# A change to a kernel

A Trainium2 kernel in Tile. Each change is traced through the code before it is run; then its result is given, and at the end why.

## The inputs

From the reference program:

~~~python
D_MODEL = 1024
BATCH = 1
SEQ = 1024
DEPTH = 1
DEC_BATCH = 8
DEC_SEQ = 16
PAST_LEN = 1024
CHUNK = 64
N_PAST_CHUNKS = 8
BAND = (N_PAST_CHUNKS + 1) * CHUNK
HEAD_DIM = 64
ATT_W = D_MODEL // 2
N_HEADS = ATT_W // HEAD_DIM
CONV_CH = D_MODEL - ATT_W
N_CONV_GROUPS = CONV_CH // HEAD_DIM
MIX_W = ATT_W + CONV_CH
PROJ_W = 3 * ATT_W + 3 * CONV_CH
CONV_W = 3
REL_CLIP = 128
D_FF = ((8 * D_MODEL // 3 + 127) // 128) * 128
EPS = 1e-6
NEG_INF = -1e30
SCALE = HEAD_DIM ** -0.5
kernel_name = "hybrid_streaming_encoder_step"
_first_inputs = setup_inputs
_narrow_inputs = setup_inputs
~~~

The reference program's inputs, by name, type and shape:

~~~text
x_prompt: float32 [1, 1024, 1024]
x_sample: float32 [8, 16, 1024]
cache_attn_k: float32 [1, 8, 512, 8, 64]
cache_attn_v: float32 [1, 8, 512, 8, 64]
state_mix_conv: float32 [1, 8, 2, 512]
state_ffn_conv: float32 [1, 8, 2, 5632]
ln1: float32 [1, 1024]
w_in: float32 [1, 1024, 3072]
rel_table: float32 [1, 8, 257]
conv_w: float32 [1, 3, 512]
attn_g: float32 [1, 512]
conv_g: float32 [1, 512]
w_out: float32 [1, 1024, 1024]
ln2: float32 [1, 1024]
w_up: float32 [1, 1024, 5632]
fconv_w: float32 [1, 3, 5632]
fconv_b: float32 [1, 5632]
w_down: float32 [1, 2816, 1024]
final_norm: float32 [1024]
~~~

## The kernel

This version passes the check below. Lines that stand in the diff are not repeated here, as marked.

~~~python
# ... lines 1 to 4 stand in the diff
from concourse import mybir
from concourse._compat import with_exitstack
F32 = mybir.dt.float32
R32 = mybir.dt.float32r
AF = mybir.ActivationFunctionType
ALU = mybir.AluOpType
P = 128
D = 1024
KT = 8
NB = 3
BT = 384
TOK = 1152
SEQ = 1024
NS = 8
TS = 16
NF = 22
PAIRS = 4
PAST = 512
NK = PAST + TS
EXT = 2 + SEQ + NS * (TS + 2)
# ... lines 25 to 31 stand in the diff
    smp = t[:, 2 + SEQ :].rearrange("p (s w) -> p s w", w=TS + 2)
    return [((0, 256), t[:, 2 + 768 : 2 + SEQ]), ((256, 384), smp[:, :, 2 : TS + 2])]
def conv_parts(t, b):
    if b < 2:
        return [((0, BT), t[:, b * BT : (b + 1) * BT])]
    smp = t[:, 2 + SEQ : 2 + SEQ + NS * (TS + 2)].rearrange("p (s w) -> p s w", w=TS + 2)
    return [((0, 256), t[:, 768:SEQ]), ((256, 384), smp[:, :, 0:TS])]
def like(ap, ref):
    if len(ref.shape) == 3:
        return ap.rearrange("p (s t) -> p s t", t=TS)
    return ap
@with_exitstack
def body(ctx: ExitStack, tc: tile.TileContext, A: dict):
    nc = tc.nc
    PSUM = bass.MemoryType.PSUM
# ... lines 47 to 53 stand in the diff
    cst = cp.tile([P, C_END], F32, name="cst")
    vecs = cp.tile([P, 36], F32, name="vecs")
    cw = cp.tile([P, 4, 3], F32, name="cw")
    chist = cp.tile([P, 4, NS, 2], F32, name="chist")
    cpst = cp.tile([P, 4, 2], F32, name="cpst")
    fw = cp.tile([P, 2 * NF, 4], F32, name="fw")
    RB = cp.tile([P, TOK], F32, name="RB")
# ... lines 61 to 67 stand in the diff
    smask = cst[:, C_SM : C_SM + 4]
    ln1, ln2, fing = vecs[:, 0:8], vecs[:, 8:16], vecs[:, 16:24]
    again, cgain = vecs[:, 24:28], vecs[:, 28:32]
    def bank(name):
        return pa.tile([P, 512], F32, tag="a", name=name)
    def load_w(src, wh=None, wl=None):
        wr = wp.tile([P, 1024], F32, tag="wr", name="wr")
        sync.dma_start(wr, src)
        if wh is None:
            wh = wp.tile([P, 1024], R32, tag="wh", name="wh")
            wl = wp.tile([P, 1024], R32, tag="wl", name="wl")
        act.activation(wh, wr, AF.Copy)
        vec.tensor_tensor(wl, wr, wh.bitcast(F32), ALU.subtract)
        return wh, wl
    def mm3(ps, lh, ll, rh, rl, start, stop):
        pe.matmul(ps, lh, rh, start=start, stop=False)
        pe.matmul(ps, lh, rl, start=False, stop=False)
        pe.matmul(ps, ll, rh, start=False, stop=stop)
    def unit(w, H, L, b, order=range(KT)):
        wh, wl = w
        ps = bank("pu")[:, :BT]
        for n, k in enumerate(order):
            ks = slice(k * P, (k + 1) * P)
            bs = slice(b * BT, (b + 1) * BT)
# ... lines 92 to 155 stand in the diff
                sq = small("gsq")
                act.activation(sq, src[:, b * BT : (b + 1) * BT], AF.Square)
                pe.matmul(st[32 * b : 32 * b + 32, :BT], ind, sq, start=True, stop=True)
            ve = small("gve")
# ... lines 160 to 167 stand in the diff
                ex = bank("pe")[:, :BT]
                rs = slice(32 * b, 32 * b + 32)
                pe.matmul(ex, selr[rs], yh[rs], start=True, stop=False)
# ... lines 171 to 223 stand in the diff
            sync.dma_start(bt, A["tab"][h])
            pool.memset(bt[0:64, 576:640], NEG)
            pool.memset(bt[64:128, 0:64], NEG)
            return bt
        def softmax(S, bias, n, halves):
            SC = p2.tile([P, 640], F32, tag="P", name="SC", bufs=5)
            nm = p2.tile([P, 1], F32, tag="nm", name="nm", bufs=4)
            l = p2.tile([P, 1], F32, tag="l", name="l", bufs=4)
            if halves:
                m = n // 2
                src = S.rearrange("p (a c) -> p a c", a=2)[:, :, :m]
                dst = SC[:, :n].rearrange("p (a c) -> p a c", a=2)
                bias = bias.rearrange("p (a c) -> p a c", a=2)
            else:
                src, dst = S[:, :n], SC[:, :n]
            vec.tensor_tensor_reduce(
                out=dst, in0=src, in1=bias, scale=-1.0, scalar=3e38, op0=ALU.add, op1=ALU.min, accum_out=nm
            )
# ... lines 242 to 252 stand in the diff
                ks = slice(kt0 * P + off, kt0 * P + off + w)
                pe.matmul(S[:, dst : dst + w], q, KH[:, ks], start=True, stop=False)
# ... lines 255 to 281 stand in the diff
                for s in range(2):
                    sync.dma_start(kc[:, s, :PAST], A["kc"][g, 4 * j + 2 * q + s])
                    t0 = (4 * j + 2 * q + s) * TS
                    pool.tensor_copy(kc[:, s, PAST:], NKt[:, g, t0 : t0 + TS])
                vc = p2.tile([P, 2, 4, P], F32, tag="k4", name="VC", bufs=6)
                for s in range(2):
                    sync.dma_start(vc[:, s], A["vc"][g, 4 * j + 2 * q + s])
                KC.append(kc)
                VC.append(vc)
            qb = QB[j]
            for hd in range(2):
                rs = slice(64 * hd, 64 * hd + 64)
                pool.tensor_copy(
# ... lines 295 to 301 stand in the diff
                        S[32 * s : 32 * s + 32, 512 * hf : 512 * hf + 264],
                        qb[:, s],
                        KC[s // 2][:, s % 2, 264 * hf : 264 * hf + 264],
                        start=True,
# ... lines 306 to 319 stand in the diff
                for s in range(4):
                    pe.matmul(
                        O[32 * s : 32 * s + 32, :P],
                        PT[:, c * P + 32 * s : c * P + 32 * s + 32],
                        VC[s // 2][:, s % 2, c],
                        start=c == 0,
                        stop=False,
                    )
            pe.matmul(O[:, :P], PT[:, 512:640], VS[:, g * P : (g + 1) * P], start=False, stop=True)
            om = p2.tile([P, P], F32, tag="om", name="om")
            vec.scalar_tensor_tensor(om, O[:, :P], l, hmask, ALU.mult, ALU.mult)
# ... lines 331 to 336 stand in the diff
            for b in range(NB):
# ... lines 338 to 343 stand in the diff
            smp = ext[:, 2 + SEQ :].rearrange("p (s w) -> p s w", w=TS + 2)
            pool.tensor_copy(smp[:, :, 0:2], chist[:, j])
            for b in range(NB):
                ps = unit(wu, xh, xl, b)
                bs = slice(b * BT, (b + 1) * BT)
                hu = small("hu")
# ... lines 350 to 355 stand in the diff
            act.activation(cv[:, :CV], ext[:, 0:CV], AF.Copy, scale=cw[:, j, 0:1])
# ... lines 357 to 385 stand in the diff
                for hd in range(2):
# ... lines 387 to 399 stand in the diff
    def bank(name):
        flip[0] ^= 1
        return (pa if flip[0] else pb).tile([P, 512], F32, tag="a", name=name)
# ... lines 403 to 418 stand in the diff
        return ML[k // 4][:, k % 4]
    def h2h(k):
        return H2H[k // 4][:, k % 4]
    def h2l(k):
        return H2L[k // 4][:, k % 4]
    sqa = big3("sqa")
    for c in range(KT):
        w = load_w(A["wout"][c])
        x2 = big3("x2")
        sync.dma_start(x2[:, :TOK].rearrange("p (b t) -> p b t", b=NB), A["x"][:, :, c].rearrange("b p t -> p b t"))
        for b in range(NB):
            ps = unit(w, mh, ml, b)
            bs = slice(b * BT, (b + 1) * BT)
            vec.tensor_tensor(x2[:, bs], ps, x2[:, bs], ALU.add)
        pool.dma_start(x2d[c], x2[:, :TOK])
        act.activation(h2h(c), x2[:, :TOK], AF.Copy, scale=ln2[:, c : c + 1])
        vec.scalar_tensor_tensor(
            h2l(c), x2[:, :TOK], ln2[:, c : c + 1], h2h(c).bitcast(F32), ALU.mult, ALU.subtract
        )
        if c == 0:
            act.activation(sqa[:, :TOK], x2[:, :TOK], AF.Square)
        else:
# ... lines 441 to 461 stand in the diff
    fhist = p3.tile([P, 2 * NF, NS, 2], F32, tag="fhist", name="fhist")
    fpst = p3.tile([P, 2 * NF, 2], F32, tag="fpst", name="fpst")
    sync.dma_start(fhist, A["fhist"])
    U0, U1 = (hp.tile([P, 4 * TOK], R32, tag="H", name=f"U{i}") for i in range(2))
    AHL = [u.rearrange("p (a t) -> p a t", a=2) for u in (U0[:, : 2 * TOK], U0[:, 2 * TOK :], U1[:, : 2 * TOK])]
    W1 = p3.tile([P, 2048], R32, name="W1")
    WD = [(u[:, o : o + 1024], u[:, o + 1024 : o + 2048]) for u, o in ((U1, 2 * TOK), (W1, 0))]
    def up_tile(n):
        w = load_w(A["wup"][n])
        ext = big3("fe")
        pool.memset(ext[:, 0:2], 0.0)
        smp = ext[:, 2 + SEQ :].rearrange("p (s w) -> p s w", w=TS + 2)
        pool.tensor_copy(smp[:, :, 0:2], fhist[:, n])
        for b in range(NB):
            ps = unit(w, h2h, h2l, b)
            for (lo, hi), dst in ext_parts(ext, b):
                vec.tensor_tensor(dst, like(ps[:, lo:hi], dst), like(RB[:, b * BT + lo : b * BT + hi], dst), ALU.mult)
        pool.tensor_copy(fpst[:, n], ext[:, SEQ : SEQ + 2])
        pool.tensor_copy(fhist[:, n], smp[:, :, TS : TS + 2])
        cv = big3("fc")
        act.activation(cv[:, :CV], ext[:, 0:CV], AF.Identity, scale=fw[:, n, 0:1], bias=fw[:, n, 3:4])
        for i in (1, 2):
            vec.scalar_tensor_tensor(cv[:, :CV], ext[:, i : i + CV], fw[:, n, i : i + 1], cv[:, :CV], ALU.mult, ALU.add)
        return cv
    def act_tile(f, dst):
        ga = up_tile(f)
        act.activation(ga[:, :CV], ga[:, :CV], AF.Silu)
        va = up_tile(NF + f)
        m = va
        vec.tensor_tensor(m[:, :SEQ], ga[:, :SEQ], va[:, :SEQ], ALU.mult)
        gs, vs = (
            t[:, 2 + SEQ : 2 + SEQ + NS * (TS + 2)].rearrange("p (s w) -> p s w", w=TS + 2)[:, :, 0:TS] for t in (ga, va)
        )
        ms = ga[:, 0:P]
        vec.tensor_tensor(ms.rearrange("p (s t) -> p s t", t=TS), gs, vs, ALU.mult)
        for src, o, n in ((m, 0, SEQ), (ms, SEQ, P)):
            act.activation(dst[:, 0, o : o + n], src[:, :n], AF.Copy)
            vec.tensor_tensor(dst[:, 1, o : o + n], src[:, :n], dst[:, 0, o : o + n].bitcast(F32), ALU.subtract)
    def down(fs, dst, wd, border=False):
        units = [(c, b) for c in range(KT) for b in range(NB)]
        if border:
            units = [(c, b) for b in range(NB) for c in range(KT)]
        for c, b in units:
            ps = bank("pd")[:, :BT]
            bs = slice(b * BT, (b + 1) * BT)
            for n, (a, w) in enumerate(zip(dst, wd)):
                cs = slice(c * P, (c + 1) * P)
                mm3(ps, w[0][:, cs], w[1][:, cs], a[:, 0, bs], a[:, 1, bs], n == 0, n == len(dst) - 1)
            av = ACC[c // 4][:, c % 4, bs]
            vec.tensor_tensor(av, ps, av, ALU.add)
    prev = None
    for ch in range(NF // 2):
        fs = (2 * ch, 2 * ch + 1)
        dst = [AHL[f % 3] for f in fs]
        for n, f in enumerate(fs):
            act_tile(f, dst[n])
            if n == 0 and prev is not None:
# ... lines 519 to 546 stand in the diff
    i = {k: np.asarray(v) for k, v in inputs.items()}
    f32 = np.float32
    xs = np.concatenate([i["x_prompt"][0], i["x_sample"].reshape(NS * TS, D)], axis=0)
    cols = np.concatenate([np.arange(0, 1024), np.arange(1536, 3072)])
    def col_tiles(w):
        return w.reshape(KT, P, -1, P).transpose(2, 1, 0, 3).reshape(-1, P, KT * P)
# ... lines 553 to 559 stand in the diff
        cst[32 * b, C_SEL : C_SEL + 64] = 1.0
        cst[32 * b + 16, C_SEL + 64 : C_SEL + P] = 1.0
    cst[:, C_HM : C_HM + P] = (r[:, None] // 16 % 2) == (r[None, :] // 64)
    cst[:, C_ST : C_ST + 64] = (r[:, None] // 32 * 16 + r[:, None] % 16) == np.arange(64)[None, :]
    cst[:, C_SM : C_SM + 4] = (r[:, None] // 32) == np.arange(4)[None, :]
    def feat(v):
        return v.reshape(-1, P).T
    vecs = np.concatenate(
        [feat(i["ln1"]), feat(i["ln2"]), feat(i["final_norm"]), feat(i["attn_g"]), feat(i["conv_g"]), np.zeros((P, 4), f32)],
        axis=1,
    )
    tab = i["rel_table"][0]
    tab = tab[:, np.minimum(P + PAST + r[:, None] - np.arange(640)[None, :], 2 * P)]
    wv = i["w_in"][0][:, 1024:1536].reshape(2, 4, P, 2, 256).transpose(3, 0, 2, 1, 4).reshape(2, 2, P, 1024)
    kc = i["cache_attn_k"][0].reshape(NS, PAST, PAIRS, P).transpose(2, 0, 3, 1)
    vc = i["cache_attn_v"][0].reshape(NS, 4, P, PAIRS, P).transpose(3, 0, 2, 1, 4)
    ins = {
        "x": xs.reshape(NB, BT, KT, P).transpose(0, 3, 2, 1),
        "win": col_tiles(i["w_in"][0][:, cols]),
        "wv": wv,
        "wout": col_tiles(i["w_out"][0]),
        "wup": col_tiles(i["w_up"][0]),
        "wdn": i["w_down"][0].reshape(NF, P, D),
        "kc": kc,
        "vc": vc,
        "chist": i["state_mix_conv"][0].reshape(NS, 2, 4, P).transpose(3, 2, 0, 1),
        "fhist": i["state_ffn_conv"][0].reshape(NS, 2, 2 * NF, P).transpose(3, 2, 0, 1),
        "vecs": vecs,
        "cw": i["conv_w"][0].reshape(3, 4, P).transpose(2, 1, 0),
        "fw": np.concatenate([i["fconv_w"][0], i["fconv_b"]], axis=0).reshape(4, 2 * NF, P).transpose(2, 1, 0),
        "tab": tab,
        "cst": cst,
    }
    outs = {
        "y": (NB, P, KT, BT),
        "kout": (PAIRS, P, 640),
        "vout": (P, 5, 512),
        "cpout": (P, 4, 2),
        "csout": (P, 4, NS, 2),
        "fpout": (P, 2 * NF, 2),
        "fsout": (P, 2 * NF, NS, 2),
    }
    ins = {k: np.ascontiguousarray(v) for k, v in ins.items()}
    nc = bacc.Bacc("TRN2", target_bir_lowering=False, num_devices=1)
    A = {}
    for k, v in ins.items():
        A[k] = nc.dram_tensor("in_" + k, v.shape, mybir.dt.from_np(v.dtype), kind="ExternalInput").ap()
    for k, s in outs.items():
        A[k] = nc.dram_tensor("out_" + k, s, F32, kind="ExternalOutput").ap()
    with tile.TileContext(nc) as tc:
        body(tc, A)
    res = run_bass_kernel_spmd(nc, [{"in_" + k: v for k, v in ins.items()}], core_ids=[0]).results[0]
    o = {k: np.asarray(res["out_" + k]) for k in outs}
    y = o["y"].transpose(0, 3, 2, 1).reshape(TOK, D)
    kk = o["kout"].transpose(2, 0, 1).reshape(640, 8, 64)
    vv = o["vout"].transpose(1, 0, 2).reshape(640, 8, 64)
    cs = o["csout"].transpose(2, 3, 1, 0).reshape(NS, 2, 512)
    fs = o["fsout"].transpose(2, 3, 1, 0).reshape(NS, 2, 2 * NF * P)
    c = np.ascontiguousarray
    return (
        c(y[:SEQ][None]),
        c(y[SEQ:].reshape(NS, TS, D)),
        c(kk[None, None, :512]),
        c(vv[None, None, :512]),
        c(o["cpout"].transpose(2, 1, 0).reshape(1, 1, 2, 512)),
        c(o["fpout"].transpose(2, 1, 0).reshape(1, 1, 2, 2 * NF * P)),
        c(kk[512:].reshape(1, NS, TS, 8, 64)),
        c(vv[512:].reshape(1, NS, TS, 8, 64)),
        c(cs[None]),
        c(fs[None]),
    )
~~~

## The check

Each version is built for the chip and then run in the instruction-level simulator with its race detector on. The run must end, and the outputs must be finite and agree with the reference within bounds. A version can fail by a data race, a semaphore race, a deadlock, NaN or inf, wrong values, a read of memory that it has not written, or a refusal by the build. The simulator fills memory that was never written with NaN and refuses most reads of bytes that still belong to an earlier tile. Tile gives a tile its slot at its first write; tiles of one tag take their slots in the order in which the code first writes them, while other ready work may be reordered; a deadlock over slots is found when the kernel is built.

## Change 1, to the kernel above

~~~diff
--- before.py
+++ after.py
@@ -1,4 +1,6 @@
+from collections import deque
 from contextlib import ExitStack
+from itertools import islice
 import numpy as np
 import concourse.bass as bass
 import concourse.tile as tile
@@ -25,7 +27,7 @@
 CV = EXT - 2
 EPS = 1e-6
 NEG = -1e30
-C_ID, C_ONE, C_IND, C_SEL, C_HM, C_ST, C_SM, C_END = 0, 128, 256, 288, 416, 544, 608, 612
+C_ID, C_ONE, C_IND, C_SEL, C_HM, C_ST, C_SM, C_SC, C_END = 0, 128, 129, 161, 289, 417, 481, 485, 486
 def ext_parts(t, b):
     if b < 2:
         return [((0, BT), t[:, 2 + b * BT : 2 + (b + 1) * BT])]
@@ -47,7 +49,7 @@
     act, vec, pool, pe, sync = nc.scalar, nc.vector, nc.gpsimd, nc.tensor, nc.sync
     cp = ctx.enter_context(tc.tile_pool(name="cp", bufs=1))
     wp = ctx.enter_context(tc.tile_pool(name="wp", bufs=2))
-    hp = ctx.enter_context(tc.tile_pool(name="hp", bufs=6))
+    hp = ctx.enter_context(tc.tile_pool(name="hp", bufs=5))
     pa = ctx.enter_context(tc.tile_pool(name="pa", bufs=4, space=PSUM))
     dp = ctx.enter_context(tc.tile_pool(name="dp", bufs=1, space=bass.MemoryType.DRAM))
     x2d = [dp.tile([P, TOK], F32, name=f"x2d{c}", tag=f"x2d{c}") for c in range(KT)]
@@ -61,7 +63,8 @@
     RT = cp.tile([P, 9], F32, name="RT")
     selr = cp.tile([P, P], R32, name="selr")
     ident = cst[:, C_ID : C_ID + P]
-    ones = cst[:, C_ONE : C_ONE + P]
+    selc = cst[:, C_SC : C_SC + 1]
+    allone = cp.tile([P, P], F32, name="allone")
     ind = cst[:, C_IND : C_IND + 32]
     hmask = cst[:, C_HM : C_HM + P]
     selt = cst[:, C_ST : C_ST + 64]
@@ -92,64 +95,72 @@
             mm3(ps, wh[:, ks], wl[:, ks], H(k)[:, bs], L(k)[:, bs], n == 0, n == KT - 1)
         return ps
     def rsqrt(tp, ve, out, npart=P, tag="h", width=BT, bufs=4):
-        r = tp.tile([P, width], F32, tag=tag, name="rsr", bufs=bufs)[:npart]
-        t = tp.tile([P, width], F32, tag=tag, name="rst", bufs=bufs)[:npart]
+        r = tp.tile([P, width], F32, tag=tag, name="rsr", bufs=bufs)[:npart, : ve.shape[1]]
+        t = tp.tile([P, width], F32, tag=tag, name="rst", bufs=bufs)[:npart, : ve.shape[1]]
         act.activation(r, ve, AF.Sqrt)
         vec.reciprocal(r, r)
         vec.tensor_tensor(t, r, r, ALU.mult)
         vec.scalar_tensor_tensor(t, t, -0.5, ve, ALU.mult, ALU.mult)
         vec.scalar_tensor_tensor(out, t, 1.5, r, ALU.add, ALU.mult)
-    def token_rstd(tp, s1, out, tag="h"):
-        ps = bank("pr")[:, :BT]
-        pe.matmul(ps, ones, s1, start=True, stop=True)
-        ve = tp.tile([P, BT], F32, tag=tag, name="rve", bufs=4)
-        vec.tensor_scalar(ve, ps, EPS, None, ALU.add)
-        rsqrt(tp, ve, out, tag=tag)
-    def sum8(sq):
-        vec.tensor_tensor(sq[:, 0:4], sq[:, 0:4], sq[:, 4:8], ALU.add)
-        vec.tensor_tensor(sq[:, 0:2], sq[:, 0:2], sq[:, 2:4], ALU.add)
-        vec.tensor_tensor(sq[:, 0], sq[:, 0], sq[:, 1], ALU.add)
-        return sq[:, 0]
+    def rstd_of(tp, rows, weight, rt, bank):
+        n = len(rows)
+        ps = bank("rs")
+        for t, row in enumerate(rows):
+            pe.matmul(ps[:, t : t + 1], row, weight, start=True, stop=True)
+        ve = tp.tile([P, 9], F32, tag="rv", name="ve", bufs=4)[:, :n]
+        vec.tensor_scalar(ve, ps[:, :n], EPS, None, ALU.add)
+        rsqrt(tp, ve, rt, tag="rv", width=9, bufs=4)
+        for lo in range(0, n, 3):
+            ps = bank("rb")
+            for t in range(lo, lo + 3):
+                d = tp.tile([P, P], F32, tag="rd", name="rd", bufs=2)
+                vec.tensor_scalar(d, allone, rt[:, t : t + 1], None, ALU.mult)
+                pe.matmul(ps[:, (t - lo) * P : (t - lo + 1) * P], d, ident, start=True, stop=True)
+            yield lo // 3, ps[:, :BT]
+    def block_rstd(tp, part, sq, rt, bank):
+        st = bank("st")
+        for k in range(KT):
+            c = slice(32 * (k % 4), 32 * (k % 4) + 32)
+            pe.matmul(st[c, :BT], allone[:, :32], sq(k), start=k < 4, stop=k >= 4)
+        act.activation(part, st[:, :BT], AF.Copy)
+        rows = [part[:, t * P : (t + 1) * P] for t in range(3)]
+        ((_, ps),) = rstd_of(tp, rows, selc, rt, bank)
+        return ps
     XH = [hp.tile([P, 4, TOK], R32, tag="H", name=f"XH{i}") for i in range(2)]
     XL = [hp.tile([P, 4, TOK], R32, tag="H", name=f"XL{i}") for i in range(2)]
     def xh(k):
         return XH[k // 4][:, k % 4]
     def xl(k):
         return XL[k // 4][:, k % 4]
-    with tc.tile_pool(name="p1", bufs=2) as p1:
-        for b in range(NB):
-            xr = p1.tile([P, KT, BT], F32, tag="xr", name="xr")
-            for q in range(2):
-                sync.dma_start(xr[:, 4 * q : 4 * q + 4], A["x"][b, :, 4 * q : 4 * q + 4])
-                if b == 0 and q == 0:
-                    pool.dma_start(vecs, A["vecs"])
-                    pool.dma_start(cst, A["cst"])
-            bs = slice(b * BT, (b + 1) * BT)
-            for k in range(KT):
-                act.activation(xh(k)[:, bs], xr[:, k], AF.Copy, scale=ln1[:, k : k + 1])
-                vec.scalar_tensor_tensor(
-                    xl(k)[:, bs], xr[:, k], ln1[:, k : k + 1], xh(k)[:, bs].bitcast(F32), ALU.mult, ALU.subtract
-                )
-            sq = p1.tile([P, KT, BT], F32, tag="sq", name="sq", bufs=1)
-            act.activation(sq, xr, AF.Square)
-            token_rstd(p1, sum8(sq), RB[:, bs])
-        pool.dma_start(cw, A["cw"])
-        pool.dma_start(chist, A["chist"])
-        pool.dma_start(fw, A["fw"])
-        ps = bank("prt")
-        for tt in range(9):
-            pe.matmul(ps[:, tt : tt + 1], RB[:, tt * P : (tt + 1) * P], ident[:, 0:1], start=True, stop=True)
-        vec.tensor_copy(RT, ps[:, :9])
-        vec.tensor_copy(selr, cst[:, C_SEL : C_SEL + P])
-    VF = hp.tile([P, 9, 512], F32, tag="H", name="VF")
     AR = hp.tile([P, 4, TOK], F32, tag="H", name="AR")
     with ExitStack() as s2:
         p2 = s2.enter_context(tc.tile_pool(name="p2", bufs=1))
-        pst = s2.enter_context(tc.tile_pool(name="pst", bufs=2, space=PSUM))
+        pst = s2.enter_context(tc.tile_pool(name="pst", bufs=1, space=PSUM))
         def big(dt=F32, name="t"):
             return p2.tile([P, EXT], dt, tag="t", name=name, bufs=3)
-        def small(name):
-            return p2.tile([P, BT], F32, tag="h", name=name, bufs=4)
+        def small(name, dt=F32):
+            return p2.tile([P, BT], dt, tag="h", name=name, bufs=4)
+        def half(name):
+            return p2.tile([P, 9 * 256], F32, tag="V2", name=name, bufs=2)
+        def load_x(b, late=()):
+            xr = [p2.tile([P, 2, BT], F32, tag="k4", name="xr", bufs=6) for _ in range(4)]
+            for q in range(4):
+                sync.dma_start(xr[q], A["x"][b, :, 2 * q : 2 * q + 2])
+                for f in late[q : q + 1]:
+                    f()
+            return xr
+        def split_x(b, xr):
+            bs = slice(b * BT, (b + 1) * BT)
+            for k in range(KT):
+                v = xr[k // 2][:, k % 2]
+                act.activation(xh(k)[:, bs], v, AF.Copy, scale=ln1[:, k : k + 1])
+                vec.scalar_tensor_tensor(
+                    xl(k)[:, bs], v, ln1[:, k : k + 1], xh(k)[:, bs].bitcast(F32), ALU.mult, ALU.subtract
+                )
+            for q in range(4):
+                act.activation(xr[q], xr[q], AF.Square)
+            ps = block_rstd(p2, small("rp"), lambda k: xr[k // 2][:, k % 2], RT[:, 3 * b : 3 * b + 3], bank)
+            vec.tensor_copy(RB[:, bs], ps)
         def group_norm(src, gain):
             st = bank("pg")
             for b in range(NB):
@@ -160,8 +171,7 @@
             vec.tensor_scalar(ve[:96], st[:96, :BT], EPS, None, ALU.add)
             y = small("gy")
             rsqrt(p2, ve[:96], y[:96], 96)
-            yh = p2.tile([P, BT], R32, tag="h", name="yh", bufs=4)
-            yl = p2.tile([P, BT], R32, tag="h", name="yl", bufs=4)
+            yh, yl = small("yh", R32), small("yl", R32)
             act.activation(yh[:96], y[:96], AF.Copy)
             vec.tensor_tensor(yl[:96], y[:96], yh[:96].bitcast(F32), ALU.subtract)
             for b in range(NB):
@@ -171,53 +181,69 @@
                 pe.matmul(ex, selr[rs], yl[rs], start=False, stop=True)
                 v = src[:, b * BT : (b + 1) * BT]
                 vec.scalar_tensor_tensor(v, v, gain, ex, ALU.mult, ALU.mult)
+        VH = {}
+        def v_tile(hf, w, tt):
+            ps = bank("pv")[:, :256]
+            for k in range(KT):
+                wh, wl = w[k // 4]
+                ks = slice((k % 4) * 256, (k % 4 + 1) * 256)
+                xs = slice(tt * P, (tt + 1) * P)
+                pe.matmul(ps, xh(k)[:, xs], wh[:, ks], start=k == 0, stop=False)
+                pe.matmul(ps, xl(k)[:, xs], wh[:, ks], start=False, stop=False)
+                pe.matmul(ps, xh(k)[:, xs], wl[:, ks], start=False, stop=k == KT - 1)
+            act.activation(VH[hf][:, tt * 256 : (tt + 1) * 256], ps, AF.Copy, scale=RT[:, tt : tt + 1])
+        def v_done(hf):
+            v = VH[hf].rearrange("p (t c) -> p t c", t=9)
+            pool.dma_start(A["vout"][:, :, hf * 256 : (hf + 1) * 256], v[:, 4:9])
+            pool.tensor_copy(VS[:, hf * 256 : (hf + 1) * 256], v[:, 8])
         def v_half(hf):
             w = [load_w(A["wv"][hf, q]) for q in range(2)]
+            VH[hf] = half(f"VH{hf}")
             for tt in range(9):
-                ps = bank("pv")[:, :256]
-                for k in range(KT):
-                    wh, wl = w[k // 4]
-                    ks = slice((k % 4) * 256, (k % 4 + 1) * 256)
-                    xs = slice(tt * P, (tt + 1) * P)
-                    pe.matmul(ps, xh(k)[:, xs], wh[:, ks], start=k == 0, stop=False)
-                    pe.matmul(ps, xl(k)[:, xs], wh[:, ks], start=False, stop=False)
-                    pe.matmul(ps, xh(k)[:, xs], wl[:, ks], start=False, stop=k == KT - 1)
-                act.activation(VF[:, tt, hf * 256 : (hf + 1) * 256], ps, AF.Copy, scale=RT[:, tt : tt + 1])
+                v_tile(hf, w, tt)
+                yield
+            v_done(hf)
         NQ = p2.tile([P, PAIRS, P], F32, name="NQ")
         NKt = p2.tile([P, PAIRS, P], F32, name="NKt")
         VS = p2.tile([P, 512], F32, name="VS")
         QB = [p2.tile([P, 4, 32], F32, name=f"QB{j}") for j in range(2)]
         NP = [p2.tile([P, NS, TS], F32, name=f"NP{j}") for j in range(2)]
-        for j in range(2):
-            pool.memset(QB[j], 0.0)
-            pool.memset(NP[j], 0.0)
+        QK = {}
+        def q_block(w, QF, b):
+            ps = unit(w, xh, xl, b)
+            bs = slice(b * BT, (b + 1) * BT)
+            vec.scalar_tensor_tensor(QF[:, bs], ps, 0.125, RB[:, bs], ALU.mult, ALU.mult)
+        def k_block(w, KF, b):
+            ps = unit(w, xh, xl, b)
+            bs = slice(b * BT, (b + 1) * BT)
+            vec.tensor_tensor(KF[:, bs], ps, RB[:, bs], ALU.mult)
+        def qk_done(g, QF, KF):
+            pool.dma_start(A["kout"][g], KF[:, 512:TOK])
+            pool.tensor_copy(NQ[:, g], QF[:, SEQ:TOK])
+            pool.tensor_copy(NKt[:, g], KF[:, SEQ:TOK])
+            QK[g] = QF, KF
         def project_qk(g):
             wq = load_w(A["win"][g])
             QF = big(name="QF")
             for b in range(NB):
-                ps = unit(wq, xh, xl, b)
-                bs = slice(b * BT, (b + 1) * BT)
-                vec.scalar_tensor_tensor(QF[:, bs], ps, 0.125, RB[:, bs], ALU.mult, ALU.mult)
+                q_block(wq, QF, b)
+                yield
             wk = load_w(A["win"][4 + g])
             KF = big(name="KF")
             for b in range(NB):
-                ps = unit(wk, xh, xl, b)
-                bs = slice(b * BT, (b + 1) * BT)
-                vec.tensor_tensor(KF[:, bs], ps, RB[:, bs], ALU.mult)
-            pool.dma_start(A["kout"][g], KF[:, 512:TOK])
-            pool.tensor_copy(NQ[:, g], QF[:, SEQ:TOK])
-            pool.tensor_copy(NKt[:, g], KF[:, SEQ:TOK])
-            return QF, KF
+                k_block(wk, KF, b)
+                yield
+            qk_done(g, QF, KF)
         def stacks(QF, KF, hd):
             own = slice(64 * hd, 64 * hd + 64)
             oth = slice(64 - 64 * hd, 128 - 64 * hd)
             QS, KH, KL = (p2.tile([P, SEQ], R32, tag="k4", name=n, bufs=6) for n in ("QS", "KH", "KL"))
+            act.activation(KH[own], KF[own, :SEQ], AF.Copy)
+            sync.dma_start(KH[oth].bitcast(F32), KH[own].bitcast(F32))
+            vec.tensor_tensor(KL[own], KF[own, :SEQ], KH[own].bitcast(F32), ALU.subtract)
+            sync.dma_start(KL[oth].bitcast(F32), KL[own].bitcast(F32))
             act.activation(QS[own], QF[own, :SEQ], AF.Copy)
             vec.tensor_tensor(QS[oth], QF[own, :SEQ], QS[own].bitcast(F32), ALU.subtract)
-            act.activation(KH[own], KF[own, :SEQ], AF.Copy)
-            vec.tensor_tensor(KL[own], KF[own, :SEQ], KH[own].bitcast(F32), ALU.subtract)
-            sync.dma_start(KH[oth].bitcast(F32), KH[own].bitcast(F32))
-            sync.dma_start(KL[oth].bitcast(F32), KL[own].bitcast(F32))
             return QS, KH, KL
         def load_bias(h):
             bt = p2.tile([P, 640], F32, tag="P", name="bt", bufs=5)
@@ -242,11 +268,11 @@
             act.activation(SC[:, :n], SC[:, :n], AF.Exp, bias=nm, scale=-1.0, accum_out=l)
             vec.reciprocal(l, l)
             return SC, l
-        def prompt_tile(g, hd, i, st, bt):
+        def prompt_front(i, st, bt):
             QS, KH, KL = st
             kt0 = max(0, i - 4)
             n = (i - kt0 + 1) * P
-            S = pst.tile([P, 1024], F32, tag="st", name="S")
+            S = pst.tile([P, 1024], F32, tag="S", name="S")
             q = QS[:, i * P : (i + 1) * P]
             parts = [(0, 0, n)] if n <= 512 else [(0, 0, 320), (512, 320, 320)]
             for dst, off, w in parts:
@@ -255,27 +281,27 @@
                 pe.matmul(S[:, dst : dst + w], q, KL[:, ks], start=False, stop=True)
             SC, l = softmax(S, bt[:, 640 - n : 640], n, n > 512)
             pool.tensor_scalar(SC[:, :n], SC[:, :n], l, 0.0, ALU.mult, ALU.add)
-            T = pst.tile([P, 1024], F32, tag="st", name="T")
-            for c in range(n // P):
+            return SC, kt0, n // P
+        def prompt_back(SC, n):
+            T = pst.tile([P, 1024], F32, tag="T", name="T")
+            for c in range(n):
                 pe.transpose(T[:, c * P : (c + 1) * P], SC[:, c * P : (c + 1) * P], ident)
-            act.activation(SC[:, :n], T[:, :n], AF.Copy)
-            return SC, kt0, n // P
-        def prompt_head_pair(g, i, st, bts):
-            pt = [prompt_tile(g, hd, i, st[hd], bts[hd]) for hd in range(2)]
+            act.activation(SC[:, : n * P], T[:, : n * P], AF.Copy)
+        def prompt_pv(g, i, pt):
             O = bank("po")
             kt0, n = pt[0][1:]
             for c in range(n):
                 for hd in range(2):
-                    col = (2 * g + hd) * 64
+                    col = (kt0 + c) * 256 + (2 * (g % 2) + hd) * 64
                     pe.matmul(
                         O[64 * hd : 64 * hd + 64, :P],
-                        VF[:, kt0 + c, col : col + 64],
+                        VH[g // 2][:, col : col + 64],
                         pt[hd][0][:, c * P : (c + 1) * P],
                         start=c == 0,
                         stop=c == n - 1,
                     )
             vec.tensor_copy(AR[:, g, i * P : (i + 1) * P], O[:, :P])
-        def sample_unit(g, j):
+        def sample_front(g, j, SB):
             KC, VC = [], []
             for q in range(2):
                 kc = p2.tile([P, 2, NK], F32, tag="k4", name="KC", bufs=6)
@@ -295,7 +321,7 @@
                     qb[rs, :, 16 * hd : 16 * hd + 16],
                     NQ[rs, g, j * 64 : j * 64 + 64].rearrange("p (s t) -> p s t", t=TS),
                 )
-            S = pst.tile([P, 1024], F32, tag="st", name="S")
+            S = pst.tile([P, 1024], F32, tag="S", name="S")
             for hf in range(2):
                 for s in range(4):
                     pe.matmul(
@@ -306,14 +332,15 @@
                         stop=True,
                     )
             SC, l = softmax(S, SB[:, :NK], NK, True)
-            np_ = NP[j]
             for s in range(4):
-                pool.tensor_scalar(np_[:, 4 * j + s], SC[:, PAST:NK], smask[:, s : s + 1], 0.0, ALU.mult, ALU.add)
-            T = pst.tile([P, 1024], F32, tag="st", name="T")
+                pool.tensor_scalar(NP[j][:, 4 * j + s], SC[:, PAST:NK], smask[:, s : s + 1], 0.0, ALU.mult, ALU.add)
+            return SC, l, VC
+        def sample_back(g, j, SC, l, VC):
+            T = pst.tile([P, 1024], F32, tag="T", name="T")
             for c in range(4):
                 pe.transpose(T[:, c * P : (c + 1) * P], SC[:, c * P : (c + 1) * P], ident)
-            pe.transpose(T[:, 512:640], np_.rearrange("p s t -> p (s t)"), ident)
-            PT = p2.tile([P, 640], F32, tag="P", name="PT", bufs=5)
+            pe.transpose(T[:, 512:640], NP[j].rearrange("p s t -> p (s t)"), ident)
+            PT = SC
             act.activation(PT, T[:, :640], AF.Copy)
             O = bank("pso")
             for c in range(4):
@@ -331,6 +358,7 @@
             O2 = bank("pso2")
             pe.matmul(O2[:, :64], om, selt, start=True, stop=True)
             act.activation(AR[:, g, SEQ + 64 * j : SEQ + 64 * j + 64], O2[:, :64], AF.Copy)
+        ZH = {}
         def mixer(j):
             wc = load_w(A["win"][12 + j])
             cf = big(name="cf")
@@ -338,6 +366,7 @@
                 ps = unit(wc, xh, xl, b)
                 bs = slice(b * BT, (b + 1) * BT)
                 vec.tensor_tensor(cf[:, bs], ps, RB[:, bs], ALU.mult)
+                yield
             wu = load_w(A["win"][16 + j])
             ext = big(name="ext")
             pool.memset(ext[:, 0:2], 0.0)
@@ -350,6 +379,7 @@
                 vec.tensor_tensor(hu, ps, RB[:, bs], ALU.mult)
                 for (lo, hi), dst in ext_parts(ext, b):
                     vec.tensor_tensor(dst, like(hu[:, lo:hi], dst), like(cf[:, b * BT + lo : b * BT + hi], dst), ALU.mult)
+                yield
             pool.tensor_copy(cpst[:, j], ext[:, SEQ : SEQ + 2])
             pool.tensor_copy(chist[:, j], smp[:, :, TS : TS + 2])
             cv = big(name="cv")
@@ -357,29 +387,91 @@
             for i in (1, 2):
                 vec.scalar_tensor_tensor(cv[:, :CV], ext[:, i : i + CV], cw[:, j, i : i + 1], cv[:, :CV], ALU.mult, ALU.add)
             wb = load_w(A["win"][8 + j])
+            if j % 2 == 0:
+                ZH[j // 2] = half(f"ZH{j // 2}")
+            z = ZH[j // 2][:, (j % 2) * TOK : (j % 2 + 1) * TOK]
             for b in range(NB):
                 ps = unit(wb, xh, xl, b)
                 bs = slice(b * BT, (b + 1) * BT)
                 zb = small("zb")
                 vec.tensor_tensor(zb, ps, RB[:, bs], ALU.mult)
                 for (lo, hi), c in conv_parts(cv, b):
-                    vec.tensor_tensor(like(ZR[:, j, b * BT + lo : b * BT + hi], c), like(zb[:, lo:hi], c), c, ALU.mult)
-            group_norm(ZR[:, j], cgain[:, j : j + 1])
-        def prompt_attention(g, QF, KF):
+                    vec.tensor_tensor(like(z[:, b * BT + lo : b * BT + hi], c), like(zb[:, lo:hi], c), c, ALU.mult)
+                yield
+            group_norm(z, cgain[:, j : j + 1])
+        fillers = deque()
+        def fill(n):
+            while n > 0 and fillers:
+                try:
+                    next(fillers[0])
+                    n -= 1
+                except StopIteration:
+                    fillers.popleft()
+        def drain():
+            while fillers:
+                fill(1)
+        def prompt_attention(g, rate):
             bts = [load_bias(2 * g + hd) for hd in range(2)]
-            st = [stacks(QF, KF, hd) for hd in range(2)]
+            st = [stacks(*QK[g], hd) for hd in range(2)]
+            todo, prev, owed = [], None, 0.0
             for i in range(8):
-                prompt_head_pair(g, i, st, bts)
-        qk = project_qk(0)
-        v_half(0)
-        prompt_attention(0, *qk)
-        v_half(1)
-        pool.tensor_copy(VS, VF[:, 8])
-        pool.dma_start(A["vout"], VF[:, 4:9])
-        for g in range(1, PAIRS):
-            qk = project_qk(g)
-            prompt_attention(g, *qk)
-        ZR = hp.tile([P, 4, TOK], F32, tag="H", name="ZR")
+                for hd in range(2):
+                    cur = (i, hd, prompt_front(i, st[hd], bts[hd]))
+                    owed += rate
+                    fill(int(owed))
+                    owed -= int(owed)
+                    if prev is not None:
+                        back(g, prev, todo)
+                    prev = cur
+            fill(1)
+            back(g, prev, todo)
+        def back(g, item, todo):
+            i, hd, (SC, kt0, n) = item
+            prompt_back(SC, n)
+            todo.append((SC, kt0, n))
+            if hd == 1:
+                prompt_pv(g, i, todo)
+                todo.clear()
+        def consts():
+            pool.dma_start(vecs, A["vecs"])
+            pool.dma_start(cst, A["cst"])
+        xr = load_x(0, [consts])
+        wq, wk = load_w(A["win"][0]), load_w(A["win"][4])
+        split_x(0, xr)
+        pool.memset(allone, 1.0)
+        for j in range(2):
+            pool.memset(QB[j], 0.0)
+            pool.memset(NP[j], 0.0)
+        QF, KF = big(name="QF"), big(name="KF")
+        q_block(wq, QF, 0)
+        k_block(wk, KF, 0)
+        split_x(1, load_x(1))
+        q_block(wq, QF, 1)
+        k_block(wk, KF, 1)
+        split_x(2, load_x(2))
+        vec.tensor_copy(selr, cst[:, C_SEL : C_SEL + P])
+        pool.dma_start(cw, A["cw"])
+        pool.dma_start(chist, A["chist"])
+        pool.dma_start(fw, A["fw"])
+        q_block(wq, QF, 2)
+        k_block(wk, KF, 2)
+        qk_done(0, QF, KF)
+        for _ in v_half(0):
+            pass
+        v1 = v_half(1)
+        fillers.extend([islice(v1, 4), project_qk(1)])
+        prompt_attention(0, 10 / 16)
+        drain()
+        fillers.extend([v1, project_qk(2)])
+        prompt_attention(1, 11 / 16)
+        drain()
+        fillers.extend([mixer(0), project_qk(3)])
+        prompt_attention(2, 15 / 16)
+        drain()
+        fillers.append(mixer(1))
+        prompt_attention(3, 9 / 16)
+        fillers.extend([mixer(2), mixer(3)])
+        prev = None
         for g in range(PAIRS):
             SB = p2.tile([P, 640], F32, tag="P", name="SB", bufs=5)
             for s in range(4):
@@ -387,13 +479,21 @@
                     r0 = 32 * s + 16 * hd
                     sync.dma_start(SB[r0 : r0 + 16, :NK], A["tab"][2 * g + hd, 0:TS, :NK])
             for j in range(2):
-                sample_unit(g, j)
-            group_norm(AR[:, g], again[:, g : g + 1])
-            mixer(g)
+                cur = (g, j, *sample_front(g, j, SB))
+                fill(2)
+                if prev is not None:
+                    sample_back(*prev)
+                    if prev[1] == 1:
+                        group_norm(AR[:, prev[0]], again[:, prev[0] : prev[0] + 1])
+                prev = cur
+        fill(1)
+        sample_back(*prev)
+        group_norm(AR[:, 3], again[:, 3:4])
+        drain()
         pool.dma_start(A["cpout"], cpst)
         pool.dma_start(A["csout"], chist)
     ctx2 = ctx.enter_context(ExitStack())
-    hq = ctx2.enter_context(tc.tile_pool(name="hq", bufs=2))
+    hq = ctx2.enter_context(tc.tile_pool(name="hq", bufs=3))
     p3 = ctx2.enter_context(tc.tile_pool(name="p3", bufs=1))
     pb = ctx2.enter_context(tc.tile_pool(name="pb", bufs=4, space=PSUM))
     flip = [0]
@@ -403,16 +503,17 @@
     def big3(name):
         return p3.tile([P, EXT], F32, tag="t", name=name, bufs=4)
     MH, ML = [], []
-    for src in (AR, ZR):
+    zr = [ZH[j // 2][:, (j % 2) * TOK : (j % 2 + 1) * TOK] for j in range(4)]
+    for src in ([AR[:, k] for k in range(4)], zr):
         h_ = hp.tile([P, 4, TOK], R32, tag="H", name="MH")
         l_ = hp.tile([P, 4, TOK], R32, tag="H", name="ML")
         for k in range(4):
-            act.activation(h_[:, k], src[:, k], AF.Copy)
-            vec.tensor_tensor(l_[:, k], src[:, k], h_[:, k].bitcast(F32), ALU.subtract)
+            act.activation(h_[:, k], src[k], AF.Copy)
+            vec.tensor_tensor(l_[:, k], src[k], h_[:, k].bitcast(F32), ALU.subtract)
         MH.append(h_)
         ML.append(l_)
     H2H = [hq.tile([P, 4, TOK], R32, tag="H", name="H2Ha"), hp.tile([P, 4, TOK], R32, tag="H", name="H2Hb")]
-    H2L = [hq.tile([P, 4, TOK], R32, tag="H", name="H2La"), hp.tile([P, 4, TOK], R32, tag="H", name="H2Lb")]
+    H2L = [hq.tile([P, 4, TOK], R32, tag="H", name="H2La"), hq.tile([P, 4, TOK], R32, tag="H", name="H2Lb")]
     def mh(k):
         return MH[k // 4][:, k % 4]
     def ml(k):
@@ -441,21 +542,9 @@
             sq = big3("sq")
             act.activation(sq[:, :TOK], x2[:, :TOK], AF.Square)
             pool.tensor_tensor(sqa[:, :TOK], sqa[:, :TOK], sq[:, :TOK], ALU.add)
-    def token_rstd3(s1, out):
-        ps = bank("pr")[:, :BT]
-        pe.matmul(ps, ones, s1, start=True, stop=True)
-        t4 = big3("rt")
-        ve = t4[:, 0:BT]
-        vec.tensor_scalar(ve, ps, EPS, None, ALU.add)
-        r, t = t4[:, BT : 2 * BT], t4[:, 2 * BT : 3 * BT]
-        act.activation(r, ve, AF.Sqrt)
-        vec.reciprocal(r, r)
-        vec.tensor_tensor(t, r, r, ALU.mult)
-        vec.scalar_tensor_tensor(t, t, -0.5, ve, ALU.mult, ALU.mult)
-        vec.scalar_tensor_tensor(out, t, 1.5, r, ALU.add, ALU.mult)
-    for b in range(NB):
-        bs = slice(b * BT, (b + 1) * BT)
-        token_rstd3(sqa[:, bs], RB[:, bs])
+    rows = [sqa[:, t * P : (t + 1) * P] for t in range(9)]
+    for b, ps in rstd_of(p3, rows, cst[:, C_ONE : C_ONE + 1], RT, bank):
+        vec.tensor_copy(RB[:, b * BT : (b + 1) * BT], ps)
     ACC = [hp.tile([P, 4, TOK], F32, tag="H", name=f"ACC{i}") for i in range(2)]
     for c in range(KT):
         sync.dma_start(ACC[c // 4][:, c % 4], x2d[c])
@@ -519,28 +608,19 @@
                 down(*prev)
         prev = (fs, dst, [load_w(A["wdn"][f], *WD[n]) for n, f in enumerate(fs)])
     down(*prev, border=True)
-    sqa = big3("sqa2")
     sync.dma_start(A["fpout"], fpst)
     sync.dma_start(A["fsout"], fhist)
     for b in range(NB):
         bs = slice(b * BT, (b + 1) * BT)
-        for q in range(2):
-            s3 = [big3("sq3") for _ in range(2)]
-            for h_ in range(2):
-                v = s3[h_][:, : 2 * BT].rearrange("p (a t) -> p a t", a=2)
-                act.activation(v, ACC[q][:, 2 * h_ : 2 * h_ + 2, bs], AF.Square)
-            vec.tensor_tensor(s3[0][:, : 2 * BT], s3[0][:, : 2 * BT], s3[1][:, : 2 * BT], ALU.add)
-            if q == 0:
-                vec.tensor_tensor(sqa[:, bs], s3[0][:, :BT], s3[0][:, BT : 2 * BT], ALU.add)
-            else:
-                vec.tensor_tensor(sqa[:, bs], sqa[:, bs], s3[0][:, :BT], ALU.add)
-                vec.tensor_tensor(sqa[:, bs], sqa[:, bs], s3[0][:, BT : 2 * BT], ALU.add)
-        token_rstd3(sqa[:, bs], RB[:, bs])
+        sq = hq.tile([P, KT, BT], F32, tag="H", name="sq3")
+        for c in range(KT):
+            act.activation(sq[:, c], ACC[c // 4][:, c % 4, bs], AF.Square)
+        ps = block_rstd(p3, big3("rp")[:, :BT], lambda k: sq[:, k], RT[:, 3 * b : 3 * b + 3], bank)
         for c in range(KT):
             av = ACC[c // 4][:, c % 4, bs]
-            vec.scalar_tensor_tensor(av, av, fing[:, c : c + 1], RB[:, bs], ALU.mult, ALU.mult)
-        for q in range(2):
-            sync.dma_start(A["y"][b, :, 4 * q : 4 * q + 4], ACC[q][:, :, bs])
+            vec.scalar_tensor_tensor(av, av, fing[:, c : c + 1], ps, ALU.mult, ALU.mult)
+        for q in range(4):
+            sync.dma_start(A["y"][b, :, 2 * q : 2 * q + 2], ACC[q // 2][:, 2 * (q % 2) : 2 * (q % 2) + 2, bs])
 def kernel(**inputs):
     import concourse.bacc as bacc
     from concourse.bass_utils import run_bass_kernel_spmd
@@ -553,7 +633,8 @@
     cst = np.zeros((P, C_END), f32)
     r = np.arange(P)
     cst[:, C_ID : C_ID + P] = np.eye(P)
-    cst[:, C_ONE : C_ONE + P] = 1.0 / D
+    cst[:, C_ONE] = 1.0 / D
+    cst[::32, C_SC] = 1.0 / D
     cst[:64, C_IND : C_IND + 16] = 1.0 / 64
     cst[64:, C_IND + 16 : C_IND + 32] = 1.0 / 64
     for b in range(4):
~~~

### Trace

1. The hunks in order.
 - Imports: `deque`, `islice`.
 - `cst` columns re-laid: `C_ONE` shrinks to one column, `C_SC` is added, `C_END` is 486.
 - `hp` goes from 6 to 5 slots.
 - `ones` goes; `selc` (a view of `cst`) and `allone` (a new `cp` tile) come.
 - `rsqrt` slices its tiles; `rstd_of` and `block_rstd` replace `token_rstd` and `sum8`. New tags are `rv` and `rd`, with banks `rs`, `rb`, `st`.
 - The `p1` phase is removed; `load_x`/`split_x` use tag `k4`, and `VF` becomes `VH` under `V2`.
 - `pst` has tags `S` and `T`, one slot each.
 - Projections, V and mixer become generators; attention is split into front and back.
 - `PT = SC`; `ZR` becomes `ZH` in `V2`.
 - New driver: loads, splits, memsets, fillers, the sample loop.
 - Phase 3: `hq` has 3 slots, `H2Lb` moves there, the final norm uses `block_rstd`.
 - Host: `cst[:, C_ONE]`, `cst[::32, C_SC]`.

2. `cst` layout. Identity is 0..127, one at 128, ind 129..160, sel 161..288, hmask 289..416, selt 417..480, smask 481..484, sc 485, end 486. The ranges are disjoint and the widths match the slices. The host fills rows 0, 32, 64, 96 of column 485 with 1/1024. Consistent.

3. Is the mathematics of `block_rstd` right? For k=0 and k=4, rows 0..31 of `st` receive sums over partitions of sq(0)+sq(4); k=3 and k=7 fill rows 96..127. `start=k < 4` clears per bank × quadrant, as the Trainium skill's PSUM page describes, so the four groups sit in different quadrants and do not disturb each other. `selc` takes one row per quadrant, giving the mean over 1024 features. `rt` for token t*128+m lands on partition m. `d` holds rt[k] across its columns, and `d.T @ ident` gives rt[n] on every row. `rb` writes three disjoint 128-column pieces, 384 fp32, inside one bank. The repeated start only clears bits of groups already finished. Sound in form.

4. Who writes the operands of those matmuls before the first read? The driver reads, in order: `xr = load_x(0, [consts])`, then `load_w` twice, then `split_x(0, xr)`, then `pool.memset(allone, 1.0)`. For b=0:
 - `vecs` and `cst` arrive by DMA in `consts`, called after the q=0 load, before `split_x`. `selc`, `ident` and `ln1` are therefore covered.
 - `xr` has four `k4` slots written, then squared in place.
 - `allone` is declared as `cp.tile([P, P], F32, name="allone")`, with no write there.
 Inside `split_x(0, ...)`, `block_rstd` issues `pe.matmul(st[c, :BT], allone[:, :32], sq(k), ...)` at k=0.

5. Could another line have filled `allone` earlier? The diff's only write to it is the memset after `split_x(0, xr)`. The name is new, so the left-out unchanged lines cannot name it. No host tensor feeds it. It is not a view of `cst`.

6. Could scheduling lift the memset above the matmul? The trace order makes the matmul a reader before the writer, so the memset becomes a write after read and is held behind it. Dependencies come from access history in code order, so no semaphore puts the write first. The same hunk repeats the read in `rstd_of`: `vec.tensor_scalar(d, allone, rt[:, t : t + 1], ...)`, again for b=0 and before the memset. By b=1 and b=2 the tile is filled, but b=0 has already consumed unwritten bytes. The tile also has no slot before its first write. This is followed to a failure: 128 × 32 fp32 values never written are read as the stationary operand.

7. PSUM. `pa` has 4 banks; `S` and `T` are 4 KiB each in one slot, 2 banks each, which makes 8. In phase 3 `pst` is gone and `pb` has 4. Fits.

8. SBUF in phase 2, bytes per partition, padded to 32.
 - `hp` 5 × 18432 = 92160; `wp` 24576.
 - `cp`: 1952+160+64+256+32+704+4608+64+512+512 = 8864.
 - `p2`: t 14112, h 6144, P 12800, k4 6 × 4224 = 25344, V2 18432.
 - Also in `p2`: NQ/NKt/VS 6144, QB/NP 2048, rd 1024, rv 256, om 512, nm and l 256, in all 87072.
 The total is 212672 against about 212,800 (about 208 KiB), tight by less than 200.
 Phase 3: 92160+55296+24576+8864 plus t 18816, fhist 2816, fpst 352, W1 8192, rd 1024, rv 256 = 212352. Both fit.

9. Slots of `H`. XH0, XH1, XL0, XL1, AR fill five. MH and ML take the four X slots, H2Hb takes AR's, and ACC and U take the MH/ML slots afterwards. The three `hq` tiles are H2Ha, H2La, H2Lb; `sq3` follows once `up_tile` has finished with them. No cycle.

10. `V2` slots: VH0, VH1, ZH0, ZH1. ZH0 is first written in `mixer(0)` during attention 2, after VH0's last use in attention 1. ZH1 is written in `mixer(2)`, after attention 3. `islice(v1, 4)` takes four tiles and the later `v1` resumes at the fifth; `v_done(1)` precedes attention 2 through `drain()`. Orderly.

11. Sample pipeline on `k4`. The fourth load of unit n+1 (VC1) waits for `sample_back(n)`, whose PE work follows S(n+1). S(n+1) needs only KC0 and KC1, the first and third loads. No loop forms.

12. `ZH` is read for MH/ML after `p2` closes. In code order those reads precede the first writes of `hq` and `p3` tiles. How the builder treats a closed pool's tile is not shown, so this is a lesser risk.

13. Weighing: the read of `allone` in `split_x(0, ...)` before `pool.memset(allone, 1.0)` is certain on every schedule and is met in the first block. NaN in `RB` would be its consequence, downstream of the read itself. The closed-pool read of `ZH` is uncertain. The forecast is a failure by a read of memory never written.

Verdict before the run: it reads memory that it has not written, or goes out of bounds (chance of passing: 3 in 100).

### Result

The version deadlocked.

~~~text
DeadlockException: Deadlock detected!
Tile wr_1685 (needed by I-1686, InstDMACopy from kernel.py::78) is waiting for a slot of tag 'wr' (without tag= or offset=, a tile's tag is its name) of pool 'wp' (bufs=2); all of that tag's slots are held by wr_1192, wr_992.
Tile wh_994 (needed by I-996, InstActivation from kernel.py::82) is waiting for a slot of tag 'wh' (without tag= or offset=, a tile's tag is its name) of pool 'wp' (bufs=2); all of that tag's slots are held by wh_775, wh_781.
Tile S_1104 (needed by I-1105, InstMatmult from kernel.py::280) is waiting for a slot of tag 'S' (without tag= or offset=, a tile's tag is its name) of pool 'pst' (bufs=1); all of that tag's slots are held by S_1059.
Tile SC_1064 (needed by I-1067, InstCustomDveAnt from kernel.py::265) is waiting for a slot of tag 'P' of pool 'p2' (bufs=5); all of that tag's slots are held by SC_1036, SC_936, SC_985, bt_727, bt_731.
If the tiles on a line above must be live at the same time, raise bufs= for their tag or give some of them another tag.
  line 690, in kernel: with tile.TileContext(nc) as tc:
~~~

## Trying a fix

`wh_994` is the first weight of `project_qk(1)`. Its two slots are held by `wh_775` and `wh_781`, both weights of `v_half(1)`. The line that sets this off, `fillers.extend([islice(v1, 4), project_qk(1)])`, stops `v1` after four of nine tiles. The other five come in attention 1, behind `project_qk(1)`, and need banks of tag `a` behind its banks, so the slots cannot come free. `wr_992` and `wr_1192` then stay held against `wr_1685`. The projection's PSUM bank precedes the `po` bank in tag `a`, so `prompt_pv` cannot free `SC_936` and `SC_985`; `SC_1064` and then `S_1104` wait. No `load_w` may stand between the parts of `v1`: projecting first supplies that, with no weight buffer more. Separately, `allone` is read before its memset, as step 4 found; that is mended too.

~~~diff
--- before.py
+++ after.py
@@ -438,6 +438,6 @@
         xr = load_x(0, [consts])
         wq, wk = load_w(A["win"][0]), load_w(A["win"][4])
+        pool.memset(allone, 1.0)
         split_x(0, xr)
-        pool.memset(allone, 1.0)
         for j in range(2):
             pool.memset(QB[j], 0.0)
@@ -460,5 +460,5 @@
             pass
         v1 = v_half(1)
-        fillers.extend([islice(v1, 4), project_qk(1)])
+        fillers.extend([project_qk(1), islice(v1, 4)])
         prompt_attention(0, 10 / 16)
         drain()
~~~

Six projection steps and then four V tiles still make ten. Attention 1 resumes `v1` at once and finishes it before `project_qk(2)` loads weights, so both slots come free in code order. `allone` is written before its first reader. No space is added. `P` needs two biases and three `SC` tiles, exactly five. The remaining risk is the later read of `ZH` after its pool closes, and the tight SBUF total; both weigh moderately. Chance of passing: 77 in 100.

The patched version passed the check.

The run has both moves in. The build finishes and the outputs agree; it was not run on a chip. Projecting first cures the deadlock: the two weight pairs stay held only while nothing else loads weights, and the split of `v1` over two attentions remains. What it gives up is the V tiles' place ahead of the projection. The `allone` move was not run alone, so its need is not proven by a run.

## Why change 1 failed

By the check's description, tiles of one tag are first written in code order, while other ready work may be reordered. So it is not enough for the deadlock that the last five V tiles stand after `project_qk(1)` in the code. Those V tiles need banks of tag `a` behind the banks of `project_qk(1)`, and these cannot be written until `wh_994` has a slot. The slots of `wh_775` and `wh_781` therefore wait for readers that themselves wait for `wh_994`. Before the change `v_half` was a plain function and ended before the next `load_w`. The second fault follows the ordering by code: a read must come after its write. There, `ones` was a view of `cst`, filled by DMA before its first reader.

On a chip. The build stops while the instructions are being ordered, so no program exists and nothing reaches a chip.

The trace in hindsight. Step 10 went wrong. Its words "`islice(v1, 4)` takes four tiles and the later `v1` resumes at the fifth" are true, but its conclusion, "Orderly", is not. It followed only tag `V2` and passed over what else a suspended generator holds: the local `w` inside `v_half` keeps two `wh` and two `wl` tiles live. Counting `load_w` calls between tile 3 and tile 4 would have shown two more. No step visited the slots of `wp`; step 8 only summed their bytes.

Step 11 has a false detail, though its conclusion stands. The fourth `k4` load of unit n+1 need not wait for `sample_back(n)`: the two `KC` tiles of unit n have their last readers in S(n), so only its two `VC` tiles stay live, and these with the four tiles of unit n+1 make six.

Steps 4 to 6 read the order of `allone` correctly from the code. The build stopped on slots first, so that fault was never reached and step 13's forecast of the failure was false. The patched version does not have that order. The read of `ZH` in step 12 did not stop the patched version, and the byte totals of step 8 hold on recount.

To carry over. When a change suspends a generator partway and lets other work run, list every tile whose last reader lies after the suspension. Count those against `bufs` of each tag that the intervening work also allocates, weight tags included. Where the count does not fit, check whether those last readers wait in turn for the intervening work, through a dependency or through the order of another tag; if they do, the build deadlocks.
